# A change to a kernel

A Trainium2 kernel in raw Bass. Each change is traced through the code before it is run; then its result is given, and at the end why.

## The inputs

From the reference program:

~~~python
D_MODEL = 1024
BATCH = 1
SEQ = 512
DEPTH = 1
DEC_BATCH = 8
DEC_SEQ = 1
PAST_LEN = 2048
PAGE_SIZE = 128
MLA_HEADS = 8
D_NOPE = 128
D_ROPE = 64
D_QK = D_NOPE + D_ROPE
D_V = 128
D_LATENT = 512
ROPE_THETA = 10000.0
Q_BLOCK = 128
D_INNER = 2 * D_MODEL
SSM_HEADDIM = 64
SSM_HEADS = D_INNER // SSM_HEADDIM
SSM_GROUPS = 4
D_STATE = 128
CONV_W = 4
CONV_DIM = D_INNER + 2 * SSM_GROUPS * D_STATE
SSD_CHUNK = 128
PEER_HEADS = 8
N_KEYS = 128
N_EXPERTS = N_KEYS * N_KEYS
D_KEY = 256
PEER_TOPK = 16
TOK_BLOCK = 128
N_ADA = 6
EPS = 1e-6
IN_SPLITS = (MLA_HEADS * D_QK, D_LATENT, D_ROPE, D_INNER, CONV_DIM, SSM_HEADS, D_MODEL, D_MODEL)
IN_DIM = sum(IN_SPLITS)
IN_OFFSETS = tuple(int(v) for v in np.cumsum(IN_SPLITS)[:-1])
kernel_name = "hybrid_mla_ssd_peer_adaln_step"
~~~

The reference program's inputs, by name, type and shape:

~~~text
x_prompt: float32 [1, 512, 1024]
x_sample: float32 [8, 1, 1024]
c_prompt: float32 [1, 1024]
c_sample: float32 [8, 1024]
cache_ckv: float32 [1, 160, 128, 512]
cache_kpe: float32 [1, 160, 128, 64]
page_table: int32 [8, 16]
state_conv: float32 [1, 8, 3, 3072]
state_ssm: float32 [1, 8, 32, 64, 128]
w_ada: float32 [1, 1024, 6144]
b_ada: float32 [1, 6144]
g_mix: float32 [1, 1024]
w_in: float32 [1, 1024, 9312]
g_q: float32 [1, 192]
g_ckv: float32 [1, 512]
w_uk: float32 [1, 512, 8, 128]
w_uv: float32 [1, 512, 8, 128]
g_k: float32 [1, 192]
conv_w: float32 [1, 4, 3072]
conv_b: float32 [1, 3072]
dt_bias: float32 [1, 32]
a_log: float32 [1, 32]
d_skip: float32 [1, 32]
g_ssm: float32 [1, 2048]
w_br_a: float32 [1, 1024, 1024]
w_br_b: float32 [1, 2048, 1024]
w_out: float32 [1, 1024, 1024]
g_ffn: float32 [1, 1024]
peer_wq: float32 [1, 1024, 2048]
peer_keys1: float32 [1, 8, 128, 128]
peer_keys2: float32 [1, 8, 128, 128]
peer_u: float32 [1, 16384, 1024]
peer_v: float32 [1, 16384, 1024]
~~~

## The kernel

This version passes the check below. Parts that the changes do not touch are left out, as marked.

~~~python
from contextlib import ExitStack, contextmanager
import numpy as np
import concourse.bass as bass
from concourse import mybir
F32 = mybir.dt.float32
I32 = mybir.dt.int32
F32R = mybir.dt.float32r
U32 = mybir.dt.uint32
ALU = mybir.AluOpType
ACT = mybir.ActivationFunctionType
X = mybir.AxisListType.X
P = 128
# ... lines 13 to 15 left out
TS = 8
T = TP + TS
TT = TP // P
H = 8
NOPE, ROPE, DV, LAT = 128, 64, 128, 512
DQK = NOPE + ROPE
KL = LAT // P
PAST, PAGE = 2048, 128
NT = PAST // PAGE
DI, HD, SH, G, N = 2048, 64, 32, 4, 128
# ... lines 26 to 28 left out
CW = 4
PH, NK, DK, TK = 8, 128, 256, 16
SL = PH * TK
IN = H * DQK + LAT + ROPE + DI + CD + SH + 2 * D
EPS = 1e-6
HALF = T // 2
# ... lines 35 to 46 left out
    def sb(self, name, shape, dt=F32):
        return self.ctx.enter_context(self.nc.sbuf_tensor(f"{self.tag}_{name}", shape, dt))
# ... lines 49 to 54 left out
    before = nc.snapshot_sems()
# ... lines 56 to 82 left out
class AdaWeights:
# ... lines 84 to 92 left out
        at, n, b = self.columns[j], len(self.w), j % 2
# ... lines 94 to 108 left out
    def copy(self, act, j, ps):
# ... lines 110 to 112 left out
        act.activation(self.quarters[:, j % 2, :], ps, ACT.Copy).then_inc(self.copied, 1)
# ... lines 114 to 122 left out
def conditioned(nc, A, K, S, h_hi, h_lo, ahead, W, ps, psP, spare, held):
    with ExitStack() as ctx:
# ... lines 125 to 130 left out
        ss, ms, rms, rstd = (m.sb(n, [P, TT + 1]) for n in ("ss", "ms", "rms", "rstd"))
        mul, add = m.sb("mul", [P, KD, TS + 1]), m.sb("add", [P, KD, TS + 1])
# ... lines 133 to 145 left out
        def _(sp):
# ... lines 147 to 156 left out
            for to, of in ahead:
                sp.dma_start(to, of).then_inc(ahead_in, 16)
# ... lines 159 to 208 left out
        def _(act):
            ada.copy(act, 0, psA[:, 0, :])
            act.wait_ge(x_in, 32)
            for t, n in enumerate(tiles):
                if t:
                    act.wait_ge(summed, t)
                act.activation(squares[0:n, :], x[0:n, t, :], ACT.Square, accum_out=ss[0:n, t:t + 1]).then_inc(summed, 1)
# ... lines 216 to 219 left out
            for t, n in enumerate(tiles):
                act.activation(x[0:n, t, :], x[0:n, t, :], ACT.Copy, scale=rstd[0:n, t:t + 1]).then_inc(normed, 1)
# ... lines 222 to 225 left out
            def rounded_rows(first, end):
                for k in range(first, end):
                    act.wait_ge(h_made, k + 1)
                    act.activation(h_hi[:, k, :], xT[:, k, :], ACT.Copy).then_inc(rounded, 1)
# ... lines 230 to 232 left out
        def _(dve):
# ... lines 234 to 263 left out
            dve.tensor_scalar(ms[:, 0:TT], ss[:, 0:TT], 1.0 / D, EPS, ALU.mult, ALU.add).then_inc(meaned, 1)
            dve.tensor_scalar(ms[0:TS, TT:NT_], ss[0:TS, TT:NT_], 1.0 / D, EPS, ALU.mult, ALU.add).then_inc(meaned, 1)
            dve.wait_ge(rooted, 2)
            dve.reciprocal(rstd[:, 0:TT], rms[:, 0:TT]).then_inc(inverted, 1)
            dve.reciprocal(rstd[0:TS, TT:NT_], rms[0:TS, TT:NT_]).then_inc(inverted, 1)
# ... lines 269 to 286 left out
def lower(dve, hi, lo, x, hi_made, lo_made, value):
    dve.wait_ge(hi_made, value)
    dve.tensor_tensor(lo, x, hi.bitcast(F32), ALU.subtract).then_inc(lo_made, 1)
# ... lines 290 to 294 left out
class ProjectionWeights:
    def __init__(self, nc, n, chunks):
        self.chunks = chunks
        self.w, self.hi, self.lo = n.sb("w", [P, 2, KD, P]), n.sb("w_hi", [P, 4, KD, P], F32R), n.sb("w_lo", [P, 4, KD, P], F32R)
# ... lines 299 to 310 left out
    def round(self, pool, c):
        if c < len(self.chunks):
# ... lines 313 to 318 left out
            pool.tensor_copy(self.hi[:, c % 4], self.w[:, c % 2]).then_inc(self.rounded, 1)
# ... lines 320 to 346 left out
class AttentionInputs:
# ... lines 348 to 350 left out
        self.raw, self.sq = spaced(0), spaced(KL * T)
        self.kpeT, self.kpe_sw = n.sb("kpeT", [ROPE, T]), n.sb("kpe_sw", [ROPE, T])
# ... lines 353 to 366 left out
    def load_latents(self, sp, A, proj):
        sp.dma_start(self.raw, proj[C_CKV:C_CKV + KL].rearrange("c p t -> p c t")).then_inc(self.ckv_in, 16)
        sp.dma_start(self.g_ckv[:, :], A["g_ckv"].rearrange("l (k p) -> p (l k)", p=P), allow_slow_non_contiguous=True).then_inc(self.ckv_in, 16)
    def load_key_weights(self, sp, A, half):
        at = slice(half * KL // 2, (half + 1) * KL // 2)
        sp.dma_start(self.w_uk[:, at], A["w_uk"].rearrange("l (k p) h d -> p (l k) (h d)", p=P)[:, at]).then_inc(self.w_uk_in, 16)
    def load_rope(self, sp, A, proj):
        half = ROPE // 2
        sp.dma_start(self.kpeT[:, :], proj[C_KPE, 0:ROPE, :]).then_inc(self.rope_in, 16)
        sp.dma_start(self.kpe_sw[0:half, :], proj[C_KPE, half:ROPE, :]).then_inc(self.rope_in, 16)
        sp.dma_start(self.kpe_sw[half:ROPE, :], proj[C_KPE, 0:half, :]).then_inc(self.rope_in, 16)
        for at in (0, ROPE):
            sp.dma_start(self.cos[at:at + ROPE, :], A["rope_cos"]).then_inc(self.rope_in, 16)
            sp.dma_start(self.sin[at:at + ROPE, :], A["rope_sin"]).then_inc(self.rope_in, 16)
    def load_queries(self, sp, A, proj):
        half = ROPE // 2
        q_rows = proj.rearrange("c p t -> (c p) t")[0:H * DQK]
        heads, pairs = q_rows.rearrange("(h r) t -> r h t", h=H), q_rows.rearrange("(i e r) t -> e r i t", e=2, r=DQK)
        sp.dma_start(self.q_n[:], heads[0:NOPE]).then_inc(self.q_in, 16)
        for e in range(2):
            at = e * ROPE
            sp.dma_start(self.q_r[at:at + ROPE], pairs[e, NOPE:DQK, :, 0:TP]).then_inc(self.q_r_in, 16)
            sp.dma_start(self.q_sw[at:at + half], pairs[e, NOPE + half:DQK, :, 0:TP]).then_inc(self.q_r_in, 16)
            sp.dma_start(self.q_sw[at + half:at + ROPE], pairs[e, NOPE:NOPE + half, :, 0:TP]).then_inc(self.q_r_in, 16)
        sp.dma_start(self.w_uv, A["w_uv"].rearrange("l (k p) h d -> p (l k) (h d)", p=P)).then_inc(self.w_uv_in, 16)
    def load_samples(self, sp, A, proj):
        half = ROPE // 2
        heads = proj.rearrange("c p t -> (c p) t")[0:H * DQK].rearrange("(h r) t -> r h t", h=H)
        sp.dma_start(self.qs_r[:], heads[NOPE:DQK, :, TP:T]).then_inc(self.qs_in, 16)
        sp.dma_start(self.qs_sw[0:half], heads[NOPE + half:DQK, :, TP:T]).then_inc(self.qs_in, 16)
        sp.dma_start(self.qs_sw[half:ROPE], heads[NOPE:NOPE + half, :, TP:T]).then_inc(self.qs_in, 16)
        column = lambda ap: ap.rearrange("(p a) -> p a", a=1)
        for n, r, g in ((self.gq_n, self.gq_r, A["g_q"]), (self.gk_n, self.gk_r, A["g_k"])):
            sp.dma_start(n[:, :], column(g[0, 0:NOPE])).then_inc(self.gains_in, 16)
            for at in (0, ROPE):
                sp.dma_start(r[at:at + ROPE, :], column(g[0, NOPE:DQK])).then_inc(self.gains_in, 16)
def attention(nc, A, K, L, I, proj, oT, spare, outs, yT, g_ssm, y_sq):
    with ExitStack() as ctx:
        m = Mem(nc, ctx, "att")
        NTL = TT + 1
        ckvT = m.sb("ckvT", [P, KL, T])
        rstd = m.sb("rstd", [P, 2, HALF])
        turned_k, turned_s = m.sb("turned_k", [ROPE, T]), m.sb("turned_s", [ROPE, H, TS])
        kpe_tok, kpe_sq, kss = m.sb("kpe_tok", [P, NTL, ROPE]), m.sb("kpe_sq", [P, ROPE]), m.sb("kss", [P, NTL])
# ... lines 411 to 415 left out
        key_sq, ss, root_k, rk = m.sb("key_sq", [P, H, NOPE]), *(m.sb(k, [P, H]) for k in ("ss", "root_k", "rk"))
# ... lines 417 to 429 left out
        bank = [m.ps(f"bank{b}", [P, 512]) for b in range(8)]
# ... lines 431 to 446 left out
        def _(sp):
# ... lines 448 to 455 left out
            sp.dma_start(outs["ckv_s"][0, :, 0, :], L["ckv_new"][:, :]).then_inc(kpe_stored, 16)
# ... lines 457 to 477 left out
        def _(pe):
# ... lines 479 to 586 left out
            pe.wait_ge(latent, 1)
# ... lines 588 to 616 left out
            pe.matmul(new, I.kpeT[:, TP:T], L["q_rope"][0:ROPE, :, :].rearrange("p b h -> p (b h)"), start=False, stop=True).then_inc(new_scored, 1)
# ... lines 618 to 637 left out
        def _(act):
            def copy_weights(h):
                act.wait_ge(w_turned, h + 1)
                act.activation(w_ukT[:, h, :], bank[4 + h % 2][:, :], ACT.Copy).then_inc(w_copied, 1)
# ... lines 642 to 649 left out
            def root(t):
                n = rows(t)
                act.wait_ge(k_meaned, t + 1)
                act.activation(root_k[0:n, :], ss[0:n, :], ACT.Sqrt, scale=1.0 / DQK, bias=K["eps"][0:n, :]).then_inc(k_rooted, 1)
            def copy_values(t):
                act.wait_ge(valued, t + 1)
                act.activation(v[:, t, 0:512], bank[2][:, :], ACT.Copy)
                act.activation(v[:, t, 512:1024], bank[3][:, :], ACT.Copy).then_inc(v_copied, 1)
            def copy_latents(t):
# ... lines 659 to 662 left out
                act.activation(out, bank[7][0:rows(t), :], ACT.Copy).then_inc(c_copied, 1)
# ... lines 664 to 668 left out
            def copy_probs(h):
                for n, (b, at, w) in enumerate(((4, 0, 512), (5, 512, 512), (6, 1024, 256))):
                    act.wait_ge(p_turned, 3 * h + n + 1)
                    act.activation(probsT[:, at:at + w], bank[b][:, 0:w], ACT.Copy).then_inc(p_copied, 1)
            def keep(h):
                act.wait_ge(weighed, h + 1)
                act.activation(oT[:, h * T:h * T + TP], bank[7][:, :], ACT.Copy).then_inc(kept, 1)
# ... lines 676 to 690 left out
            act.activation(kpe_tok[:, 0:TT, :].rearrange("p t d -> p (t d)"), bank[6][:, 0:TT * ROPE], ACT.Copy).then_inc(kpe_copied, 1)
            act.activation(kpe_tok[0:TS, TT, :], bank[6][0:TS, TT * ROPE:NTL * ROPE], ACT.Copy).then_inc(kpe_copied, 1)
# ... lines 693 to 695 left out
            for t in range(NTL):
# ... lines 697 to 699 left out
                act.activation(kpe_sq[0:n, :], kpe_tok[0:n, t, :], ACT.Square, accum_out=kss[0:n, t:t + 1]).then_inc(kpe_summed, 1)
# ... lines 701 to 705 left out
            act.activation(q_sum, bank[6][:, :], ACT.Copy).then_inc(q_moved, 1)
# ... lines 707 to 731 left out
        def _(dve):
# ... lines 733 to 738 left out
            def mean(t):
# ... lines 740 to 745 left out
                dve.tensor_scalar(ss[0:n, :], ss[0:n, :], kss[0:n, t:t + 1], None, ALU.add).then_inc(k_meaned, 1)
# ... lines 747 to 768 left out
            def shares(h):
                dve.wait_ge(exped, TT * (h + 1))
                then(dve.reciprocal(share[:, :], total[:, :]))
                for q in range(TT):
                    at = slice(PACK[q], PACK[q] + (q + 1) * P)
# ... lines 774 to 776 left out
            then(dve.reciprocal(rstd[:, :, :], rstd[:, :, :]))
            for k in range(KL):
                last = dve.scalar_tensor_tensor(halves(ckvT[:, k, :]), halves(I.raw[:, k, :]), I.g_ckv[:, k:k + 1], rstd[:, :, :], ALU.mult, ALU.mult)
            last.then_inc(latent, 1)
            dve.wait_ge(I.rope_in, 112)
            for at in (0, ROPE):
                rows_ = slice(at, at + ROPE // 2)
                then(dve.tensor_scalar(I.sin[rows_, :], I.sin[rows_, :], -1.0, None, ALU.mult))
            rope(I.kpeT[:, :], I.kpe_sw[:, :], turned_k[:, :], I.cos[0:ROPE, :], I.sin[0:ROPE, :]).then_inc(k_roped, 1)
# ... lines 786 to 804 left out
            dve.scalar_tensor_tensor(L["q_rope"][0:ROPE, :, :].rearrange("p b h -> p h b"), I.qs_r[:, :, :], gg_r[0:ROPE, :], rs[0:ROPE, :, :], ALU.mult, ALU.mult)
# ... lines 806 to 814 left out
            for j in range(2):
                dve.wait_ge(s_turned, j + 1)
                for k in range(KL):
                    last = dve.tensor_copy(L["q_lat"][:, k, :, 4 * j:4 * j + 4].rearrange("p b g -> p g b"),
# ... lines 819 to 835 left out
            then(dve.tensor_tensor(L["new"][:, :, :], bank[2][0:TS, 0:TS * H].rearrange("p (b h) -> p b h", h=H),
                                   rk[0:TS, :].unsqueeze(1).to_broadcast([TS, TS, H]), ALU.mult))
            dve.tensor_tensor(L["new"][:, :, :], L["new"][:, :, :], mask[:, :, :], ALU.add).then_inc(newed, 1)
# ... lines 839 to 854 left out
def convolution(nc, A, K, S, W, FIRST, h_hi, h_lo, proj, outs, psP, ps):
    with ExitStack() as ctx:
        m = Mem(nc, ctx, "cnv")
        NB = 3
        params = m.sb("params", [P, KC, NP])
        raw, y = m.sb("raw", [P, NB, CW - 1 + T]), m.sb("y", [P, NB, T])
# ... lines 861 to 878 left out
        def _(pool):
            pool.memset(raw[:, :, 0:CW - 1], 0.0).then_inc(padded, 1)
# ... lines 881 to 892 left out
        def _(pe):
            def turn_rows(c):
# ... lines 895 to 897 left out
                pe.transpose(psR[:, c // 4 % 2, (c % 4) * P:(c % 4 + 1) * P], raw[:, c % NB, TP:], K["ident"][:, :]).then_inc(rows_turned, 1)
# ... lines 899 to 905 left out
        def _(act):
# ... lines 907 to 909 left out
            for c in range(KC + 1):
                if c < KC:
# ... lines 912 to 917 left out
                    act.activation(raw[:, s, CW - 1:].rearrange("p (s t) -> p s t", s=2), ps[:, c % 2, :, 0:HALF], ACT.Copy).then_inc(drained, 1)
                    act.wait_ge(drained, c + 1)
                    act.activation(y[:, s, 0:TP], raw[:, s, 0:TP], ACT.Identity, scale=params[:, c, NR:NR + 1],
# ... lines 921 to 926 left out
                if c and c % 4 == 0:
                    g = c // 4 - 1
                    cols = slice(g * 512, (g + 1) * 512)
# ... lines 930 to 934 left out
            act.activation(S["dt_raw"][:, :].rearrange("p (s t) -> p s t", s=2), ps[0:SH, KC % 2, :, 0:HALF], ACT.Copy).then_inc(drained, 1)
            act.activation(y[ROPE:P, 0, :].rearrange("p (s t) -> p s t", s=2), ps[ROPE:P, KC % 2, :, 0:HALF], ACT.Copy).then_inc(drained, 1)
# ... lines 937 to 939 left out
        def _(dve):
# ... lines 941 to 947 left out
            for c in range(KC):
# ... lines 949 to 951 left out
                for t in range(1, CW):
                    tap = params[:, c, NR + t:NR + t + 1]
                    dve.scalar_tensor_tensor(y[:, s, 0:TP], raw[:, s, t:t + TP], tap, y[:, s, 0:TP], ALU.mult, ALU.add)
                    held_t = params[:, c, t:NR:CW - 1] if t < CW - 1 else raw[:, s, CW - 1 + TP:]
# ... lines 956 to 967 left out
def prompt_scan(nc, A, K, S, W, FIRST, h_hi, h_lo, proj, acs_dram, outs, shared, I, ps):
# ... lines 969 to 971 left out
    with ExitStack() as ctx:
# ... lines 973 to 983 left out
        bank = [m.ps(f"bank{b}", [P, 512]) for b in range(4)]
# ... lines 985 to 1007 left out
        TOKENS, CB, Y, GROWTH, USES = 0, 5, 6, 10, 14
# ... lines 1009 to 1054 left out
        def _(pool):
            for n in range(2, GATES):
                W.round(pool, FIRST + n)
            for to, of in PAIRED[:BY_POOL]:
                pool.wait_ge(squared, max(z_order.index(to), z_order.index(of)) + 1)
                pool.tensor_tensor(z_of[to], z_of[to], z_of[of], ALU.add).then_inc(paired, 1)
            pool.wait_ge(paired, BY_POOL)
        @block.tensor
        def _(pe):
# ... lines 1064 to 1068 left out
            for c in range(TT):
                at = slice(c * P, (c + 1) * P)
# ... lines 1071 to 1084 left out
                for q in range(4):
# ... lines 1086 to 1090 left out
                    for h in range(8 * q, 8 * q + 8):
                        to = bank_of(c, Y + q)[HD * (h % 2):HD * (h % 2) + HD, (h // 2 % 4) * P:(h // 2 % 4 + 1) * P]
                        last = pe.matmul(to, x_tok[:, h * HD:(h + 1) * HD], seg[:, h, :], start=True, stop=(c == 0))
                        if c:
                            last = pe.matmul(to, state[:, h * HD:(h + 1) * HD], ce[:, h, :], start=False, stop=True)
# ... lines 1096 to 1111 left out
        def _(act):
            def drain(n):
# ... lines 1114 to 1116 left out
                act.activation(out[:, n % 2].rearrange("p (s t) -> p s t", s=2), ps_of(n)[:, :, 0:HALF], ACT.Copy).then_inc(drained, 1)
# ... lines 1118 to 1123 left out
            for c in range(TT):
                for q in range(5):
# ... lines 1126 to 1130 left out
                    act.activation(x_tok[:, q * 512:(q + 1) * 512] if q < 4 else b_tok[:, :], bank_of(c, TOKENS + q)[:, :], ACT.Copy).then_inc(copied, 1)
# ... lines 1132 to 1153 left out
            act.activation(I.sq, I.raw, ACT.Square).then_inc(I.raw_sq, 1)
# ... lines 1155 to 1157 left out
        def _(dve):
# ... lines 1159 to 1169 left out
            for c in range(TT):
                at = slice(c * P, (c + 1) * P)
# ... lines 1172 to 1230 left out
            for to, of in PAIRED[BY_POOL:]:
                dve.wait_ge(squared, max(z_order.index(to), z_order.index(of)) + 1)
                dve.tensor_tensor(z_of[to], z_of[to], z_of[of], ALU.add).then_inc(paired_last, 1)
            dve.wait_ge(paired_last, KI // 2 - BY_POOL)
        return [z_of[to] for to, _ in PAIRED]
def sample_scan(nc, A, K, S, W, FIRST, h_hi, h_lo, proj, acs_dram, outs, I, ps):
    ORDER = 9
    with ExitStack() as ctx:
# ... lines 1239 to 1249 left out
        NB = 2
# ... lines 1251 to 1275 left out
        def _(act):
# ... lines 1277 to 1282 left out
            for c, chunk in enumerate(CHUNKS):
# ... lines 1284 to 1286 left out
                act.activation(out[:, c % 2].rearrange("p (s t) -> p s t", s=2), ps_of(c)[:, :, 0:HALF], ACT.Copy if chunk < C_Z else ACT.Silu).then_inc(drained, 1)
# ... lines 1288 to 1293 left out
                if c == TURN + 3:
                    act.wait_ge(acs_stored, 16)
                    for q in range(4):
                        heads = slice(q * SH // G, (q + 1) * SH // G)
# ... lines 1298 to 1350 left out
        def _(dve):
# ... lines 1352 to 1389 left out
            for b in range(TS):
# ... lines 1391 to 1396 left out
                for g in range(G):
                    ks = slice(4 * g, 4 * g + 4)
# ... lines 1399 to 1404 left out
                for g in range(G):
                    ks = slice(4 * g, 4 * g + 4)
# ... lines 1407 to 1416 left out
def merge(nc, A, K, proj, x, x_lo, mT, parts, ada_dram):
    with ExitStack() as ctx:
# ... lines 1419 to 1451 left out
        def _(pe):
            def branch(c, outs, first, ks):
                pe.wait_ge(W.lowered, c + 1)
                for k in range(KD):
                    if c < 3:
                        pe.wait_ge(lowered, KD * c + k + 1)
                    for out, cols in outs:
                        last = products(pe, out, (W.hi[:, c % 4, k, :], W.lo[:, c % 4, k, :]), (x_hi[:, ks + k, cols], x_lo[:, ks + k, cols]),
                                        first and k == 0, not first and k == KD - 1 or ks == KI and k == KD - 1)
                last.then_inc(W.multiplied, 1)
            for d in range(KD):
                b = d % 2
                halves = [(psB[:, b, s, 0:HALF], slice(s * HALF, (s + 1) * HALF)) for s in range(2)]
                if d >= 2:
                    pe.wait_ge(used, d - 1)
                branch(3 * d, [(psA[:, b, :], slice(0, TP))], True, KI)
# ... lines 1468 to 1476 left out
        def _(act):
# ... lines 1478 to 1485 left out
            def round_x(first, end):
                for k in ORDER[first:end]:
                    act.activation(x_hi[:, k, 0:width(k)], x[:, k, 0:width(k)], ACT.Copy).then_inc(rounded, 1)
# ... lines 1489 to 1502 left out
        def _(dve):
# ... lines 1504 to 1507 left out
            def split_x(first, end):
                for n, k in enumerate(ORDER[first:end]):
                    at = slice(0, width(k))
# ... lines 1511 to 1535 left out
GS = 4
# ... lines 1537 to 1543 left out
PAGES = TS * NT
QW = H
WX = QW + H * NOPE + QW
# ... lines 1547 to 1557 left out
    s2, v, at, at_f, cand, cand2, best, j, part, part_f, hot, picked, exps, total, count = (find[k] for k in (
        "s2", "v", "at", "at_f", "cand", "cand2", "best", "j", "part", "part_f", "hot", "picked", "exps", "total", "count"))
# ... lines 1560 to 1608 left out
def experts(nc, A, K, L, parts, shared, D_, outs):
    with ExitStack() as ctx:
        m = Mem(nc, ctx, "mix")
        h2, gate2 = m.sb("h2", [P, 2, D]), m.sb("gate2", [P, D])
        ids, gate = m.sb("ids", [P, TT, SL], I32), m.sb("gate", [P, TT, SL])
        dots, coef = m.sb("dots", [P, 2, SL]), m.sb("coef", [P, 2, SL])
        sc = m.sb("sc", [P, UNITS, 2, NK])
        find = search_buffers(m)
        ss2, ms2, rms2, rstd2 = (m.sb(n, [P, TT]) for n in ("ss2", "ms2", "rms2", "rstd2"))
        ss, kss, raw = m.sb("ss", [P, 2, NT, H]), m.sb("kss", [P, 2, NT]), m.sb("raw", [P, 2, NT, H])
        rstd, s = m.sb("rstd", [P, NT, H]), m.sb("s", [P, NT + 1, 32])
        top, top_row, diag8 = m.sb("top", [P, H]), m.sb("top_row", [H, 1]), m.sb("diag8", [H, H])
# ... lines 1621 to 1626 stand in the diff
        s_s = m.sb("s_s", [P, 2, NK])
        ids_s, gate_s = m.sb("ids_s", [P, TK], I32), m.sb("gate_s", [P, TK])
        ids_half, gate_half = m.sb("ids_half", [P, EXTRA], I32), m.sb("gate_half", [P, EXTRA])
# ... lines 1630 to 1641 left out
        with ExitStack() as middle:
# ... lines 1643 to 1646 left out
            ckvT, kpeT = e.sb("ckvT", [P, 2, KL, P]), e.sb("kpeT", [2 * ROPE, 2, P])
# ... lines 1648 to 1667 left out
        keys_s = shared[:, 0:2048].rearrange("p (s h n) -> p s h n", s=2, h=PH)
        keysT_s = shared[:, 2048:4096].rearrange("p (j n) -> p j n", j=2 * PH)
        pair = [m.ps(f"pair{b}", [P, 2, 512]) for b in range(4)]
        bank = [pair[b // 2][:, b % 2, :] for b in range(8)]
        psT, psK, psN, psO = bank[0], bank[1], (bank[2], bank[3], bank[4]), bank[5]
        acc = pair[3][:, :, :].rearrange("p c n -> p (c n)")
        S = m.sem
        x_in, x1_stored, wo_in = [S(f"x_in{t}") for t in range(TT)], [S(f"x1_stored{b}") for b in range(2)], [S(f"wo_in{j}") for j in range(4)]
        half_normed = S("half_normed")
        gate1p_in, res_summed, x1_made, mul_made = S("gate1p_in"), S("res_summed"), S("x1_made"), S("mul_made")
# ... lines 1678 to 1684 left out
        u_in, u_used = [S(f"u_in{k}") for k in range(UR)], [S(f"u_used{k}") for k in range(UR)]
        v_in, v_used = [S(f"v_in{k}") for k in range(VR)], [S(f"v_used{k}") for k in range(VR)]
# ... lines 1687 to 1693 stand in the diff
             "lowered", "exped_p", "sums_made", "sums_spread", "shared", "weighed", "o_copied", "o_turned", "o_made"))
        (uv_in, a_in, out_in, gate1_in, scale_in, shift_in, muls_made, x1s_in, wqs_in, keyss_in, gate2s_in) = (S(n) for n in (
# ... lines 1696 to 1709 left out
        score_of = lambda unit: sc[:, unit]
        page_rows = lambda r: ckv[:, r, :] if r < NPG - SHARED else ckv_shared[:, r - (NPG - SHARED), :]
        ring = lambda g: (g + NPG - SHARED) % NPG
        rope_rows = lambda g: o_raw[:, g * ROPE:(g + 1) * ROPE] if g < SHARED else kpe[:, ring(g), :]
        rope_pair = lambda g: o_raw[:, g * ROPE:(g + 2) * ROPE] if g < SHARED else kpe[:, ring(g):ring(g) + 2, :].rearrange("p r c -> p (r c)")
        w_out_k = lambda k: (w_out_lo if k < KD // 2 else w_out_hi)[:, k % (KD // 2), :]
        wo_k = lambda k: (w_lo if k < KD // 2 else w_hi)[:, k % (KD // 2), :]
        FIRST = 3
        steps = [(h, (0,)) for h in range(FIRST)] + [(h, tuple(range(TT))) for h in range(FIRST, PH)] + [(h, tuple(range(1, TT))) for h in range(FIRST)]
        score_groups = [[[t for t in tiles if t // 2 == c] for c in range(2) if any(t // 2 == c for t in tiles)] for _, tiles in steps]
# ... lines 1720 to 1728 left out
        end = [page_slot[(q + 1) * NT - 1] + PAGE_LAG for q in range(TS)]
# ... lines 1730 to 1750 left out
        def _(sp):
# ... lines 1752 to 1792 left out
            sp.wait_ge(res_summed, 2 * TT)
            sp.dma_start(wx[:, :, QW:QW + H * NOPE], heads("w_uk")).then_inc(wx_in, 16)
            def load_page(g):
# ... lines 1796 to 1802 stand in the diff
                if n >= len(steps) - 4:
                    for g in range(2 * (n - len(steps) + 4), 2 * (n - len(steps) + 4) + 2):
                        load_page(g)
            sp.wait_ge(scored, len(steps))
            for g in range(SHARED, PAGES):
                if g >= NPG:
                    sp.wait_ge(weighed, (g - NPG) // NT + 1)
# ... lines 1810 to 1840 left out
        def _(pool):
            def hold(sem, value):
                pool.wait_ge(sem, value)
                pool.sem_inc(held, 1)
            pool.iota(find["count_i"][:, :], pattern=[[1, TK]], base=0, channel_multiplier=0).then_inc(counted, 1)
            pool.memset(s[:, :, :], 0.0).then_inc(zeroed, 1)
# ... lines 1847 to 1852 stand in the diff
                    pool.memset(q_wide[:, :, :, :], 0.0).then_inc(wide_zeroed, 1)
                if x < NSLOT + EXTRA:
                    if x % TK == 0 and x < NSLOT:
# ... lines 1856 to 1870 left out
        def _(pe):
# ... lines 1872 to 1892 left out
            def choose(n):
                tiles = steps[n][1]
                cols = slice(tiles[0] * P, (tiles[-1] + 1) * P)
# ... lines 1896 to 1898 left out
                to = bank[5 if n < FIRST else 1]
                for side in range(2):
                    last = pe.transpose(to[:, side * P:(side + 1) * P], keys[:, n % 2, side, :], K["ident"][:, :])
# ... lines 1902 to 1932 left out
            def turn(g):
# ... lines 1934 to 1939 left out
                if g % 2 == 0:
                    after(pe, rope_copied, g // 2)
                    pe.transpose(psK[:, 0:P], rope_pair(g), K["ident"][:, :]).then_inc(rope_turned, 1)
            def page_bank(g, j):
                b, odd = g // NT, g // NT % 2
                lo, hi = ((QW * odd, 392), (392, 776), (776, WX - QW * (1 - odd)))[j]
                if j == 0:
                    if g % NT == 0:
                        pe.wait_ge(q_set, b + 1)
# ... lines 1949 to 1965 stand in the diff
                pe.wait_ge(v_in[x % VR], 16 * (x // VR + 1))
                pe.wait_ge(weighted_s, k // GS + 1)
                if k == 0:
# ... lines 1969 to 1981 left out
            for x in range(XEND):
# ... lines 1983 to 1993 left out
                for q in ending(x, 12):
                    pe.wait_ge(exped_p, q + 1)
                    pe.wait_ge(shared, q + 1)
                    for t in range(NT):
                        to = psO[32 * (t % 4):32 * (t % 4) + 32, :]
                        pe.matmul(to, s[:, t, :], page_rows(ring(q * NT + t)), start=(t < 4), stop=(t >= NT - 4 and t % 4 != 0), skip_group_check=True)
                    pe.matmul(psO[0:32, :], s[0:TS, NT, :], L["ckv_new"][:, :], start=False, stop=True, skip_group_check=True).then_inc(weighed, 1)
# ... lines 2001 to 2013 left out
                if TAIL <= x < TAIL + 4:
# ... lines 2015 to 2018 left out
                    for h in range(2 * (x - TAIL), 2 * (x - TAIL) + 2):
                        for k in range(KL):
                            last = pe.matmul(bank[2][:, h * TS:(h + 1) * TS], w_uv[:, k, h * DV:(h + 1) * DV], L["o_lat"][:, :, k * H + h],
# ... lines 2022 to 2024 left out
                def quarter_product(to, x_s, w, c, used):
                    for k in range(KD):
                        last = pe.matmul(to[WIDE * (k % 4):WIDE * (k % 4) + WIDE, :], x_s[:, k, :], w(k)[:, c * 512:(c + 1) * 512], start=(k < 4), stop=(k >= 4), skip_group_check=True)
                    last.then_inc(used, 1)
                def turn_quarters(to, c, done):
                    for d in range(4):
                        last = pe.matmul(to[:, d * TS:(d + 1) * TS], quarters[c][:, d * P:(d + 1) * P], sel[:, :], start=True, stop=True)
# ... lines 2032 to 2088 left out
        def _(act):
# ... lines 2090 to 2097 left out
            def keys_copy(n):
                act.wait_ge(keys_turned, n + 1)
                after(act, scored, n - 1)
                act.activation(keysT[:, n % 2].rearrange("p s n -> p (s n)"), bank[5 if n < FIRST else 1][:, 0:2 * P], ACT.Copy).then_inc(keys_copied, 1)
            def queries_copy(n):
                w = len(steps[n][1]) * P
                after(act, scored, n)
                for side in range(2):
                    act.wait_ge(q_summed, 2 * n + side + 1)
                    act.activation(qT[:, side, 0:w], bank[2 + side][:, 0:w], ACT.Copy).then_inc(q_copied, 1)
            def scores_copy(n):
# ... lines 2109 to 2112 left out
                for ts in score_groups[n]:
                    lo, c = ts[0], ts[0] // 2
                    cols = slice(lo % 2 * 2 * NK, (lo % 2 + len(ts)) * 2 * NK)
                    act.activation(score_rows[:, lo:lo + len(ts), h], bank[4 + c][:, cols].rearrange("p (t s n) -> p t s n", t=len(ts), s=2), ACT.Copy).then_inc(s_copied, 1)
            def rows_copy(t):
                for c in range(2):
                    act.wait_ge(h2_turned, 2 * t + c + 1)
                    act.activation(h2T[:, 4 * c:4 * c + 4, t * P:(t + 1) * P], bank[2 + c][:, :].rearrange("p (k n) -> p k n", k=4), ACT.Copy).then_inc(h2_copied, 1)
# ... lines 2121 to 2131 left out
            def page_copy(g):
                act.wait_ge(turned, g + 1)
                after(act, keyed, 3 * (g - 1))
                act.activation(ckvT[:, g % 2].rearrange("p k n -> p (k n)"), psT, ACT.Copy).then_inc(copied, 1)
                if g % 2 == 0:
                    act.wait_ge(rope_turned, g // 2 + 1)
                    act.activation(kpeT[:, g // 2 % 2, :], psK[:, 0:P], ACT.Copy).then_inc(rope_copied, 1)
            def page_squares(g, j):
                b, t, odd = g // NT, g % NT, g // NT % 2
                if j == 0:
                    after(act, meaned, b - 1)
                    after(act, drained, 3 * g)
                    act.activation(kpe_sq[:, :], rope_rows(g), ACT.Square, accum_out=kss[:, b % 2, t:t + 1])
                act.wait_ge(keyed, 3 * g + j + 1)
                for h in range(3 * j, min(3 * j + 3, H)):
                    at = (QW if j == 0 else 0) + (h - 3 * j) * NOPE
                    last = act.activation(psN[j][:, at:at + NOPE], psN[j][:, at:at + NOPE], ACT.Square, accum_out=ss[:, b % 2, t, h:h + 1])
                if j == 2 * odd:
                    last = act.activation(raw[:, b % 2, t, :], psN[0][:, 0:QW] if not odd else psN[2][:, 256:256 + QW], ACT.Copy)
                last.then_inc(drained, 1)
            for x in range(XEND):
                if x % GS == GS - 1 and x < NSLOT:
                    half, at = x // SL % 2, x % SL - (GS - 1)
                    act.wait_ge(u_used[x % UR], x // UR + 1)
                    act.activation(coef[:, half, at:at + GS], dots[:, half, at:at + GS], ACT.Gelu).then_inc(gelued, 1)
# ... lines 2157 to 2168 left out
                if x == 30:
                    for b in range(2):
                        act.activation(wx[:, :, 0:QW] if b == 0 else wx[:, :, WX - QW:WX], L["q_lat"][:, :, b, :], ACT.Copy).then_inc(q_set, 1)
# ... lines 2172 to 2175 left out
                if x in page_at:
# ... lines 2177 to 2179 left out
                    if g % NT == 1 and 2 <= g // NT + 1 < TS:
                        b = g // NT + 1
                        act.wait_ge(keyed, 3 * NT * (b - 1))
                        act.activation(wx[:, :, 0:QW] if b % 2 == 0 else wx[:, :, WX - QW:WX], L["q_lat"][:, :, b, :], ACT.Copy).then_inc(q_set, 1)
                for q in ending(x, 1):
                    act.wait_ge(meaned, q + 1)
                    act.activation(rstd[:, :, :], rstd[:, :, :], ACT.Sqrt, scale=1.0 / DQK, bias=K["eps"][:, :]).then_inc(rooted, 1)
# ... lines 2187 to 2189 left out
                for q in ending(x, 13):
                    act.wait_ge(weighed, q + 1)
                    act.activation(o_raw[:, :], psO, ACT.Copy).then_inc(o_copied, 1)
# ... lines 2193 to 2206 left out
                if x == TAIL + 4:
                    act.wait_ge(valued, 1)
                    act.activation(oT_s[:, :, 0:TS], bank[2][:, 0:H * TS].rearrange("p (h b) -> p h b", h=H), ACT.Copy).then_inc(oTs_copied, 1)
                for c in range(2):
                    if x == TAIL + 6 + c:
                        act.wait_ge(a_used, c + 1)
                        act.activation(quarters[c][:, :], bank[c][:, :], ACT.Copy).then_inc(a_copied, 1)
                    if x == TAIL + 12 + c:
                        act.wait_ge(out_used, c + 1)
                        act.activation(quarters[c][:, :], bank[c][:, :], ACT.Copy).then_inc(out_copied, 1)
# ... lines 2217 to 2222 left out
                if x == TAIL + 24:
                    act.wait_ge(turned_s, 1)
                    act.activation(h2T_s[:, :, 0:TS], bank[2][:, 0:KD * TS].rearrange("p (k b) -> p k b", k=KD), ACT.Copy).then_inc(h2Ts_copied, 1)
                if TAIL + 25 <= x < TAIL + 29:
                    c = x - TAIL - 25
                    act.wait_ge(keyss_turned, c + 1)
                    act.activation(keysT_s[:, 4 * c:4 * c + 4, :], bank[c % 2][:, :].rearrange("p (j n) -> p j n", j=4), ACT.Copy).then_inc(keyss_copied, 1)
                if TAIL + 26 <= x < TAIL + 30:
# ... lines 2231 to 2233 left out
                    act.activation(quarters[c % 2][:, :], bank[4 - c % 2][:, :], ACT.Copy).then_inc(wqs_copied, 1)
                if x == TAIL + 32:
                    act.wait_ge(qs_summed, 4)
                    act.wait_ge(wide_zeroed, 1)
                    for side in range(2):
                        for at in (0, PH * TS):
                            act.activation(q_wide[:, side, :, at:at + TS], bank[2][:, P:P + 2 * PH * TS].rearrange("p (h s b) -> p s h b", h=PH, s=2)[:, side], ACT.Copy).then_inc(qs_spread, 1)
                if x == TAIL + 36:
                    act.wait_ge(ss_scored, 2)
                    act.activation(s_s[:, :, :], bank[3][:, 0:2 * NK].rearrange("p (s n) -> p s n", s=2), ACT.Copy).then_inc(ss_copied, 1)
# ... lines 2244 to 2250 left out
            for c in range(2):
                cols = slice(c * 512, (c + 1) * 512)
# ... lines 2253 to 2257 left out
        def _(dve):
# ... lines 2259 to 2262 left out
            dve.tensor_copy(newpad[0:TS, :, :], L["new"][:, :, :])
# ... lines 2264 to 2273 left out
            def norm(t):
                to = h2[:, t, :] if t < 2 else xt[t % 2]
# ... lines 2276 to 2280 left out
                then(dve.scalar_tensor_tensor(to, xt[t % 2], rstd2[:, t:t + 1], mul2, ALU.mult, ALU.mult))
                dve.tensor_tensor(to, to, add2, ALU.add).then_inc(normed, 1)
            dve.wait_ge(gate1p_in, 16)
            dve.wait_ge(x_in[0], 16)
            for c in range(2):
                cols = slice(c * 512, (c + 1) * 512)
# ... lines 2287 to 2296 left out
            for c in range(2):
                cols = slice(c * 512, (c + 1) * 512)
# ... lines 2299 to 2332 left out
            for x in range(XEND):
# ... lines 2334 to 2337 left out
                        residual(t)
                    if x == NORM_AT[t]:
                        norm(t)
# ... lines 2341 to 2346 stand in the diff
                    after(dve, weighed, q)
                    dve.tensor_tensor(s[:, 0:NT, 0:H], raw[:, q % 2], rstd[:, :, :], ALU.mult)
                    then(dve.tensor_copy(s[:, NT, 0:H], newpad[:, q, :]))
                    dve.tensor_reduce(top[:, :], s[:, :, 0:H].rearrange("p t h -> p h t"), X, ALU.max).then_inc(topped, 1)
                for q in ending(x, 6):
                    dve.wait_ge(top_turned, q + 1)
                    then(dve.tensor_reduce(top_row[:, :], psO[0:H, 0:P], X, ALU.max))
                    dve.tensor_scalar(diag8[:, :], K["ident"][0:H, 0:H], top_row[:, :], None, ALU.mult).then_inc(diag8_made, 1)
                for q in ending(x, 8):
                    dve.wait_ge(top_spread, q + 1)
                    dve.tensor_tensor(s[:, :, 0:H], s[:, :, 0:H], psO[:, 128:128 + H].unsqueeze(1).to_broadcast([P, NT + 1, H]), ALU.subtract).then_inc(lowered, 1)
# ... lines 2358 to 2363 left out
                for q in ending(x, 19):
                    dve.wait_ge(o_turned, q + 1)
                    dve.wait_ge(shared, q + 1)
                    dve.tensor_tensor(L["o_lat"][:, q, :].rearrange("p (k h) -> p k h", h=H), psO[:, 0:KL * H].rearrange("p (k h) -> p k h", h=H),
# ... lines 2368 to 2406 left out
                if x == SAMPLE_SEARCH + PARTS // 2:
                    dve.wait_ge(found, PARTS * (UNITS + 1))
                    for lo, hi, cols in ((0, P // 2, slice(0, EXTRA)), (P // 2, P, slice(EXTRA, TK))):
                        dve.tensor_copy(ids_half[lo:hi, :], ids_s[lo:hi, cols]).then_inc(halved, 1)
                        then(dve.tensor_copy(gate_half[lo:hi, :], gate_s[lo:hi, cols]))
# ... lines 2412 to 2423 left out
                if x >= GS + 1 and (x - GS - 1) % GS == 0:
                    g = (x - GS - 1) // GS
                    half, at = g * GS // SL % 2, g * GS % SL
                    if g < NSLOT // GS:
# ... lines 2428 to 2430 left out
                        dve.tensor_tensor(coef[:, half, at:at + GS], coef[:, half, at:at + GS], gate[:, g * GS // SL, at:at + GS], ALU.mult).then_inc(weighted, 1)
# ... lines 2432 to 2445 left out
            for c in range(2):
                cols = slice(c * 512, (c + 1) * 512)
# ... lines 2448 to 2450 left out
def step(nc, A, outs, D_):
    with ExitStack() as whole:
# ... lines 2453 to 2455 left out
        L = {"q_lat": m.sb("q_lat", [P, KL, TS, H]), "q_rope": m.sb("q_rope", [2 * ROPE, TS, H]), "new": m.sb("new", [TS, TS, H]),
# ... lines 2457 to 2459 left out
        with ExitStack() as front:
# ... lines 2461 to 2496 left out
            with ExitStack() as part:
                part.enter_context(own_semaphores(nc))
                Mem(nc, part, "mla").sb("place", [P, INPUTS_PLACE])
                attention(nc, A, K, L, I, D_["proj"], oT, S["x"][:, KI:KC, :], outs, S["x"][:, 0:KI, :], S["g_ssm"], y_sq)
            merge(nc, A, K, D_["proj"], S["x"], x_lo, shared[:, :].rearrange("p (k t) -> p k t", k=KD), parts, D_["ada"])
        with ExitStack() as part:
            part.enter_context(own_semaphores(nc))
            experts(nc, A, K, L, parts, shared, D_, outs)
def copies(nc, tag, pairs, name):
    with ExitStack() as ctx:
# ... lines 2507 to 2509 left out
        def _(sp):
            for to, of in pairs:
                sp.dma_start(to, of).then_inc(done, 16)
            sp.wait_ge(done, 16 * len(pairs))
def store(nc, tag, pairs):
    copies(nc, tag, [(to, of[:]) for to, of in pairs], "stored")
def load(nc, tag, pairs):
    copies(nc, tag, [(to[:], of) for to, of in pairs], "loaded")
# ... lines 2518 to 2523 left out
def rope_tables():
    half = ROPE // 2
    pos = np.concatenate([np.arange(TP), np.full(TS, PAST)]).astype(np.float32)
    inv = (10000.0 ** (-np.arange(half) / half)).astype(np.float32)
# ... lines 2528 to 2551 left out
~~~

## The check

Each version is built for the chip and then run in the instruction-level simulator with its race detector on. The run must end, and the outputs must be finite and agree with the reference within bounds. A version can fail by a data race, a semaphore race, a deadlock, NaN or inf, wrong values, a read of memory that it has not written, or a refusal by the build. The simulator fills memory that was never written with NaN and refuses most reads of bytes that still belong to an earlier tile. The race detector takes semaphore waits and drains, with what follows from them, as order. Queue order serves between TensorE's matmuls and transposes, except in the row-tile case below; on another engine it does not order a compute instruction's write after an earlier compute instruction's read, whatever the distance. It also counts as data races, when nothing orders them, two engines on one PSUM bank and 32-partition quadrant, reads included; two matmuls from different row tiles of one tiling mode into one bank and quadrant; and two Pool instructions in which different Q7 cores both read or both write the same 16 partitions, the cores being counted from each operand's start partition. A wait on an engine's compute instruction covers its earlier compute instructions. Most reads of SBUF or PSUM bytes last written under another tensor's name are refused, padding included.

## Change 1, to the kernel above

~~~diff
--- before.py
+++ after.py
@@ -1615,12 +1615,13 @@
         sc = m.sb("sc", [P, UNITS, 2, NK])
         find = search_buffers(m)
         ss2, ms2, rms2, rstd2 = (m.sb(n, [P, TT]) for n in ("ss2", "ms2", "rms2", "rstd2"))
-        ss, kss, raw = m.sb("ss", [P, 2, NT, H]), m.sb("kss", [P, 2, NT]), m.sb("raw", [P, 2, NT, H])
+        ss, kss, raw = m.sb("ss", [P, 2, NT, H]), m.sb("kss", [P, 2, NT]), m.sb("raw", [P, 2, NT // 2, 4, H])
         rstd, s = m.sb("rstd", [P, NT, H]), m.sb("s", [P, NT + 1, 32])
         top, top_row, diag8 = m.sb("top", [P, H]), m.sb("top_row", [H, 1]), m.sb("diag8", [H, H])
         part_sum, share, o_raw = m.sb("part_sum", [P, H]), m.sb("share", [P, H]), m.sb("o_raw", [P, LAT])
         newpad, sel, kpe_sq = m.sb("newpad", [P, TS, H]), m.sb("sel", [P, H]), m.sb("kpe_sq", [P, ROPE])
         table = m.sb("table", [1, PAGES], I32)
+        q_pair = m.sb("q_pair", [2 * ROPE, TS, 2, H])
         mine, mineT = m.sb("mine", [P, TS]), m.sb("mineT", [TS, P // TS, TS])
         oT_s, mT_s, h2T_s = m.sb("oT_s", [P, H, WIDE]), m.sb("mT_s", [P, KD, WIDE]), m.sb("h2T_s", [P, KD, WIDE])
         ss_s, ms_s, rms_s, rstd_s = (m.sb(n, [TS, 1]) for n in ("ss_s", "ms_s", "rms_s", "rstd_s"))
@@ -1687,7 +1688,7 @@
         gelued, weighted, x1b_in, y_made, y_stored, h2_in, held = (S(n) for n in (
             "gelued", "weighted", "x1b_in", "y_made", "y_stored", "h2_in", "held"))
         page_in = [S(f"page_in{r}") for r in range(NPG // 4)]
-        rope_turned, rope_copied, rope_spread = S("rope_turned"), S("rope_copied"), S("rope_spread")
+        rope_turned, rope_copied, rope_spread, pair_zeroed = S("rope_turned"), S("rope_copied"), S("rope_spread"), S("pair_zeroed")
         (turned, copied, keyed, drained, q_set, meaned, rooted, topped, top_turned, diag8_made, top_spread, lowered, exped_p,
          sums_made, sums_spread, shared, weighed, o_copied, o_turned, o_made) = (S(n) for n in (
              "turned", "copied", "keyed", "drained", "q_set", "meaned", "rooted", "topped", "top_turned", "diag8_made", "top_spread",
@@ -1712,6 +1713,9 @@
         ring = lambda g: (g + NPG - SHARED) % NPG
         rope_rows = lambda g: o_raw[:, g * ROPE:(g + 1) * ROPE] if g < SHARED else kpe[:, ring(g), :]
         rope_pair = lambda g: o_raw[:, g * ROPE:(g + 2) * ROPE] if g < SHARED else kpe[:, ring(g):ring(g) + 2, :].rearrange("p r c -> p (r c)")
+        latent = lambda b: raw[:, b % 2, :, 2:4, :] if b % 2 == 0 else raw[:, b % 2, :, 0:4:3, :]
+        turned_part = lambda b: raw[:, b % 2, :, 0:2, :] if b % 2 == 0 else raw[:, b % 2, :, 1:3, :]
+        by_pair = lambda ap: ap.rearrange("p (n e) h -> p n e h", e=2)
         w_out_k = lambda k: (w_out_lo if k < KD // 2 else w_out_hi)[:, k % (KD // 2), :]
         wo_k = lambda k: (w_lo if k < KD // 2 else w_hi)[:, k % (KD // 2), :]
         FIRST = 3
@@ -1796,7 +1800,9 @@
                 page = sp.value_load(table[0:1, g:g + 1], min_val=0, max_val=A["cache_ckv"].shape[1] - 1)
                 sp.dma_start(page_rows(ring(g)), A["cache_ckv"][0, bass.ds(page, 1)].rearrange("a p c -> (a p) c")).then_inc(page_in[ring(g) // 4], 16)
                 sp.dma_start(rope_rows(g), A["cache_kpe"][0, bass.ds(page, 1)].rearrange("a p c -> (a p) c")).then_inc(page_in[ring(g) // 4], 16)
-            sp.dma_start(L["q_rope"][ROPE:2 * ROPE], L["q_rope"][0:ROPE]).then_inc(rope_spread, 16)
+            sp.wait_ge(pair_zeroed, 1)
+            for e in range(2):
+                sp.dma_start(q_pair[e * ROPE:(e + 1) * ROPE, :, e, :], L["q_rope"][0:ROPE]).then_inc(rope_spread, 16)
             sp.wait_ge(table_in, 16)
             for n in range(5, len(steps)):
                 query_weights(n)
@@ -1847,6 +1853,7 @@
             pool.memset(newpad[:, :, :], NEG).then_inc(zeroed, 1)
             for tile in (oT_s, mT_s, h2T_s):
                 pool.memset(tile[:, :, :], 0.0).then_inc(zeroed, 1)
+            pool.memset(q_pair[:, :, :, :], 0.0).then_inc(pair_zeroed, 1)
             for x in range(NSLOT + EXTRA + BEHIND):
                 if x == TAIL + 8:
                     hold(weighed, TS)
@@ -1949,17 +1956,17 @@
                     if g == 0:
                         pe.wait_ge(wx_in, 16)
                         pe.wait_ge(s_copied, scores_before[-1])
-                        pe.wait_ge(rope_spread, 16)
+                        pe.wait_ge(rope_spread, 32)
                     pe.wait_ge(copied, g + 1)
                     pe.wait_ge(rope_copied, g // 2 + 1)
                 after(pe, drained, 3 * (g - 1) + j + 1)
-                to = psN[j][:, QW * odd * (j == 0):QW * odd * (j == 0) + hi - lo]
+                start = 0 if j else 2 * QW + QW * odd
+                to = psN[j][:, start:start + hi - lo]
+                if j == 2 * odd and g % 2 == 0:
+                    pe.matmul(psN[0][:, 0:2 * QW] if not odd else psN[2][:, 256 + QW:256 + 3 * QW], kpeT[:, g // 2 % 2, :],
+                              q_pair[:, b, :, :].rearrange("p e h -> p (e h)"), start=True, stop=True)
                 for k in range(KL):
                     last = pe.matmul(to, ckvT[:, g % 2, k, :], wx[:, k, lo:hi], start=(k == 0), stop=(k == KL - 1))
-                    if k == 0 and j == 2 * odd:
-                        half = slice(ROPE * (g % 2), ROPE * (g % 2) + ROPE)
-                        pe.matmul(psN[0][:, 0:QW] if not odd else psN[2][:, 256:256 + QW], kpeT[half, g // 2 % 2, :], L["q_rope"][half, b, :],
-                                  start=False, stop=False)
                 last.then_inc(keyed, 1)
             def expert_row(k):
                 x = NSLOT + k
@@ -2144,10 +2151,12 @@
                     act.activation(kpe_sq[:, :], rope_rows(g), ACT.Square, accum_out=kss[:, b % 2, t:t + 1])
                 act.wait_ge(keyed, 3 * g + j + 1)
                 for h in range(3 * j, min(3 * j + 3, H)):
-                    at = (QW if j == 0 else 0) + (h - 3 * j) * NOPE
+                    at = (3 * QW if j == 0 else 0) + (h - 3 * j) * NOPE
                     last = act.activation(psN[j][:, at:at + NOPE], psN[j][:, at:at + NOPE], ACT.Square, accum_out=ss[:, b % 2, t, h:h + 1])
                 if j == 2 * odd:
-                    last = act.activation(raw[:, b % 2, t, :], psN[0][:, 0:QW] if not odd else psN[2][:, 256:256 + QW], ACT.Copy)
+                    lo = (2 * QW if g % 2 else 0) if not odd else 256
+                    to = raw[:, b % 2, t // 2].rearrange("p e h -> p (e h)")[:, 3 * QW * (g % 2):3 * QW + QW * (g % 2)]
+                    last = act.activation(to, psN[j][:, lo:lo + (1 if g % 2 else 3) * QW], ACT.Copy)
                 last.then_inc(drained, 1)
             for x in range(XEND):
                 if x % GS == GS - 1 and x < NSLOT:
@@ -2341,11 +2350,12 @@
                 for q in ending(x, 0):
                     dve.wait_ge(drained, 3 * NT * (q + 1))
                     dve.tensor_tensor(rstd[:, :, :], ss[:, q % 2], kss[:, q % 2].unsqueeze(2).to_broadcast([P, NT, H]), ALU.add).then_inc(meaned, 1)
+                    then(dve.tensor_tensor(latent(q), latent(q), turned_part(q), ALU.add))
                 for q in ending(x, 3):
                     dve.wait_ge(rooted, q + 1)
                     then(dve.reciprocal(rstd[:, :, :], rstd[:, :, :]))
                     after(dve, weighed, q)
-                    dve.tensor_tensor(s[:, 0:NT, 0:H], raw[:, q % 2], rstd[:, :, :], ALU.mult)
+                    dve.tensor_tensor(by_pair(s[:, 0:NT, 0:H]), latent(q), by_pair(rstd[:, :, :]), ALU.mult)
                     then(dve.tensor_copy(s[:, NT, 0:H], newpad[:, q, :]))
                     dve.tensor_reduce(top[:, :], s[:, :, 0:H].rearrange("p t h -> p h t"), X, ALU.max).then_inc(topped, 1)
                 for q in ending(x, 6):
~~~

### Trace

1. The hunks, in order.
- `raw` grows from `[P, 2, 16, 8]` to `[P, 2, 8, 4, 8]`: four slots of H for each page pair.
- New SBUF tensor `q_pair` of shape `[128, 8, 2, 8]`.
- New semaphore `pair_zeroed`.
- New views `latent`, `turned_part` and `by_pair` on `raw`, `s` and `rstd`.
- SP: waits for `pair_zeroed`, then two DMAs from `L["q_rope"][0:ROPE]` into `q_pair`, each adding 16 to `rope_spread`.
- Pool: a memset of `q_pair` increments `pair_zeroed`.
- PE `page_bank`: `rope_spread` wait becomes 32, the columns of `psN[0]` shift, and the rope matmul becomes one full-K matmul per pair with `start=True, stop=True`, issued before the latent matmuls.
- ACT `page_squares`: `at` moves to `3 * QW`, and the copy into `raw` takes 3 or 1 slots.
- DVE: one added add of `turned_part` into `latent`, and the multiply reads `latent(q)`.

2. Is `q_pair` written before it is read, and in order? The memset covers all of it. SP waits on `pair_zeroed` 1, then writes partitions 0:64 at e=0 and 64:128 at e=1. PE waits for `rope_spread` 32, the full count of both DMAs. The memset comes before Pool's `for x` loop with no wait in front of it in the printed lines, so SP's wait closes no cycle. The dropped copy into `L["q_rope"][64:128]` was read only by the removed matmul among the printed lines of `experts`. The `pair_zeroed` and `rope_spread` waits close this question.

3. What does the rope matmul compute? `rope_pair(g)` is [128 tokens, 128], so `kpeT[:, g // 2 % 2, :]` holds page g on rows 0:64 and page g+1 on rows 64:128. `q_pair[:, b]` is block diagonal, [128, 16]. Output columns 0:8 are the rope scores of page g, and columns 8:16 are those of page g+1. Both operands are SBUF float32 starting at partition 0, and the output is PSUM. `rope_copied` at `g // 2 + 1` is awaited at j=0, ahead of j=0 and j=2 in the PE queue.

4. Column layout, with QW=8 and WX=1040.
- Even b, j=0: lo=0, hi=392, start=16, `to` = 16:408. Latent scores land at 16:24, heads from 24, matching `at = 3 * QW`. Rope goes to 0:16.
- Odd b, j=0: lo=8, width 384, start=24, `to` = 24:408, heads from 24 again.
- j=1: 0:384, unchanged.
- j=2, odd b: 776:1040 gives width 264; heads 0:256, latent scores 256:264. Rope goes to 264:280.
All ranges are disjoint and below column 512.

5. Does the second `start=True` in one bank harm the rope result? The Trainium skill, "PSUM — Partial Sum Buffer", states that a first matmul clears the written-bits of the bank, not the data, and that unwritten bytes stay readable. It warns about two groups open at once in one bank. Here the rope group is a single matmul, closed before k=0 starts, and nothing accumulates onto columns 0:16 or 264:280 afterwards. The latent group runs k=0..3 with nothing in between. Both are full 128-row matmuls, so queue order serves. The rope data survives.

6. Ordering of the bank. The rope matmul follows `after(pe, drained, 3 * (g - 1) + j + 1)`, so ACT has finished page g-1 in `psN[j]`. `keyed` is incremented by the k=3 matmul, which covers the earlier rope matmul. ACT waits for `keyed` at `3 * g + j + 1` before the copy. For g=0, j=0 the wait is 1; for g=16, j=2 it is 51; for g=127, j=2 it is 384, with no rope matmul since g is odd.

7. The copy into `raw`.
- g=0 (b=0, t=0): lo=0, source 0:24, `to` = 0:24; slots 0,1,2 = rope page 0, rope page 1, latent page 0.
- g=1: lo=16, source 16:24, `to` = 24:32; slot 3 = latent page 1.
- g=16 (b=1): lo=256, source 256:280, slots 0,1,2 = latent, rope even, rope odd.
- g=17 and g=127: source 256:264 into slot 3.
NT=16 is even, so g and t share parity. Every slot of every pair is written. For even b, `latent` = slots 2:4 and `turned_part` = 0:2. For odd b, `0:4:3` = slots 0 and 3, and `turned_part` = 1:3. Each page receives its own rope term. The shapes are [128, 8, 2, 8] on all operands, and `by_pair` maps t = 2n+e in the same way. The values agree.

8. The added DVE add against its neighbours. It follows `dve.wait_ge(drained, 3 * NT * (q + 1))`, so ACT's copies for batch q are complete. It is wrapped in `then(...)`, whose definition is left out; its use after `reciprocal` marks it as the same-engine wait, which stands between the add and the multiply at `ending(x, 3)`. The earlier DVE read of this half of `raw`, the multiply for q-2, is covered through `drained`, `meaned` and that chain. Both SBUF inputs start at partition 0.

9. Is ACT's overwrite of `raw[:, b % 2]` ordered after the add? ACT's release is `after(act, meaned, b - 1)`, reached by the `rstd` add of batch q = b-2. The new add is issued after that increment, so `meaned` at q+1 does not cover it. The unchanged multiply reading `raw` for q has the same position, later still, so a second path has to be found in the printed lines.

10. Is there a second path? ACT's printed `ending(x, 1)` waits on `meaned` only. The multiply is followed by the `topped` increment, which leads through `lowered`, `exped_p` and `weighed` to `act.wait_ge(weighed, q + 1)` at `ending(x, 13)`; PE waits for `exped_p` at `ending(x, 12)`. A wait on a DVE instruction covers its earlier ones, so any such wait for q covers the add of q, which precedes the multiply of q in the DVE queue. ACT's first write to that half for q+2 is the copy at g = 16(q+2), behind all 16 pages of batch q+1. The slot positions `page_slot` and `PAGE_LAG` are left out. Sixteen pages take at least 16 slots if `page_at` holds one page per slot, against offsets 12 and 13 after `end[q]`. ACT also has a wait before that: `meaned` at q+2 for batch q+3 is not needed here. The printed lines show no unordered pair that is certain, and the first ACT write still falls on the same trip, t=0 and j=2·odd, as before.

11. Counts and space. `keyed`, `drained`, `meaned` and `topped` keep their increments: three, three, one and one per unit. Growth is 1024 bytes for `raw` plus 512 for `q_pair` per partition; the total cannot be formed from the printed lines. One more semaphore is taken.

12. Weighing. Layout, values, written bytes and semaphore counts all close. No fault follows from the printed lines. The riskiest new access is the in-place DVE add on `raw`, closed in front by `dve.wait_ge(drained, 3 * NT * (q + 1))` and behind by `then(...)` and the `topped` chain that reaches ACT before its next write. The smaller risk is 1.5 KiB more SBUF. The forecast is that this version passes.

Verdict before the run: it passes the check (chance of passing: 80 in 100).

### Result

The version passed the check. It also gave the right result on a Trainium2 chip.

## Why change 1 passed

A near version failed with a data race:

~~~text
PsumBankConflict: PSUM bank conflict (core 0): DVE READ(mix_pair0) and the earlier PE WRITE(mix_pair0) both use PSUM bank 1, partitions 0-31, and nothing orders them: the earlier instruction is PE instruction #6265 and engine DVE is only synchronized with PE instructions through #6247.
Prior Instruction I-19001 :  PE Matmult wait:S[mix_rope_copied]>=9 out=[dt.float32@mix_pair0_set+512:[[1024, 128], [1, 128]]] in=[dt.float32@all_ident_set:[[128, 128], [1, 128]], dt.float32@pag_kpe_set+640:[[1536, 128], [1, 128]]] start_tensor_calc=True stop_tensor_calc=True is_transpose=True tile_size=(128, 128) tile_position=(0, 0)  update:S[mix_rope_turned]++1
[cut]
~~~

From that version to this one (the hunks that bear on the fault; 4 others are left out):

~~~diff
--- before.py
+++ after.py
@@ -1672,5 +1672,4 @@
         bank = [pair[b // 2][:, b % 2, :] for b in range(8)]
         psT, psK, psN, psO = bank[0], bank[1], (bank[2], bank[3], bank[4]), bank[5]
-        rope_of = lambda b: psK[:, P + b % 2 * NT * H:P + (b % 2 + 1) * NT * H].rearrange("p (t h) -> p t h", t=NT)
         acc = pair[3][:, :, :].rearrange("p c n -> p (c n)")
         S = m.sem
@@ -1955,17 +1957,16 @@
                         pe.wait_ge(wx_in, 16)
                         pe.wait_ge(s_copied, scores_before[-1])
+                        pe.wait_ge(rope_spread, 32)
                     pe.wait_ge(copied, g + 1)
+                    pe.wait_ge(rope_copied, g // 2 + 1)
                 after(pe, drained, 3 * (g - 1) + j + 1)
-                to = psN[j][:, QW * odd * (j == 0):QW * odd * (j == 0) + hi - lo]
+                start = 0 if j else 2 * QW + QW * odd
+                to = psN[j][:, start:start + hi - lo]
+                if j == 2 * odd and g % 2 == 0:
+                    pe.matmul(psN[0][:, 0:2 * QW] if not odd else psN[2][:, 256 + QW:256 + 3 * QW], kpeT[:, g // 2 % 2, :],
+                              q_pair[:, b, :, :].rearrange("p e h -> p (e h)"), start=True, stop=True)
                 for k in range(KL):
                     last = pe.matmul(to, ckvT[:, g % 2, k, :], wx[:, k, lo:hi], start=(k == 0), stop=(k == KL - 1))
                 last.then_inc(keyed, 1)
-                if j == 1 and g % 2 == 0:
-                    t = g % NT
-                    if g == 0:
-                        pe.wait_ge(rope_spread, 32)
-                    pe.wait_ge(rope_copied, g // 2 + 1)
-                    pe.matmul(rope_of(b)[:, t:t + 2, :].rearrange("p t h -> p (t h)"), kpeT[:, g // 2 % 2, :], q_pair[:, b, :, :].rearrange("p e h -> p (e h)"),
-                              start=True, stop=True).then_inc(roped, 1)
             def expert_row(k):
                 x = NSLOT + k
@@ -2151,8 +2152,10 @@
                 act.wait_ge(keyed, 3 * g + j + 1)
                 for h in range(3 * j, min(3 * j + 3, H)):
-                    at = (QW if j == 0 else 0) + (h - 3 * j) * NOPE
+                    at = (3 * QW if j == 0 else 0) + (h - 3 * j) * NOPE
                     last = act.activation(psN[j][:, at:at + NOPE], psN[j][:, at:at + NOPE], ACT.Square, accum_out=ss[:, b % 2, t, h:h + 1])
                 if j == 2 * odd:
-                    last = act.activation(raw[:, b % 2, t, :], psN[0][:, 0:QW] if not odd else psN[2][:, 256:256 + QW], ACT.Copy)
+                    lo = (2 * QW if g % 2 else 0) if not odd else 256
+                    to = raw[:, b % 2, t // 2].rearrange("p e h -> p (e h)")[:, 3 * QW * (g % 2):3 * QW + QW * (g % 2)]
+                    last = act.activation(to, psN[j][:, lo:lo + (1 if g % 2 else 3) * QW], ACT.Copy)
                 last.then_inc(drained, 1)
             for x in range(XEND):
@@ -2348,11 +2351,10 @@
                     dve.wait_ge(drained, 3 * NT * (q + 1))
                     dve.tensor_tensor(rstd[:, :, :], ss[:, q % 2], kss[:, q % 2].unsqueeze(2).to_broadcast([P, NT, H]), ALU.add).then_inc(meaned, 1)
-                    dve.wait_ge(roped, NT // 2 * (q + 1))
-                    then(dve.tensor_tensor(raw[:, q % 2], raw[:, q % 2], rope_of(q), ALU.add))
+                    then(dve.tensor_tensor(latent(q), latent(q), turned_part(q), ALU.add))
                 for q in ending(x, 3):
                     dve.wait_ge(rooted, q + 1)
                     then(dve.reciprocal(rstd[:, :, :], rstd[:, :, :]))
                     after(dve, weighed, q)
-                    dve.tensor_tensor(s[:, 0:NT, 0:H], raw[:, q % 2], rstd[:, :, :], ALU.mult)
+                    dve.tensor_tensor(by_pair(s[:, 0:NT, 0:H]), latent(q), by_pair(rstd[:, :, :]), ALU.mult)
                     then(dve.tensor_copy(s[:, NT, 0:H], newpad[:, q, :]))
                     dve.tensor_reduce(top[:, :], s[:, :, 0:H].rearrange("p t h -> p h t"), X, ALU.max).then_inc(topped, 1)
~~~

The weak spot is which PSUM bank holds the pair's rope scores and which engine reads them. The deciding rule is in the Trainium skill, "PSUM — Partial Sum Buffer": two engines must not use one bank and quadrant at once, even at different columns.

The near version wrote the scores to `rope_of(b)`, columns 128 to 384 of `psK`, and DVE read them after `dve.wait_ge(roped, NT // 2 * (q + 1))`. `psK` is `bank[1]`, the second half of `pair[0]`, offset 512 in the message. By the message, DVE is synchronized with PE only through #6247. The conflicting write, #6265, waits on `rope_copied` at 9, so it is `pe.transpose(psK[:, 0:P], rope_pair(g), ...)` at g = 18, a page of the next batch. The read is likely the add of `rope_of(q)` for q = 0; its lines are cut.

Here the rope matmul writes spare columns of `psN[0]` (0:16) or `psN[2]` (264:280). `after(pe, drained, 3 * (g - 1) + j + 1)` keeps it behind ACT's previous use of that bank, and `act.wait_ge(keyed, 3 * g + j + 1)` keeps ACT's copy behind it. DVE adds from `raw` in SBUF. In the kernel above and here, `psK`'s printed reader in the page loop is ACT's `page_copy`, ordered by `rope_turned` and `rope_copied`. The chip run gave the right result.

The trace in hindsight. The forecast was right. Step 6 decided it: `drained` before the rope matmul and `keyed` after it close the bank; steps 5 and 7 close the values. Step 9 calls the multiply unchanged, but the diff rewrites its operands; only its place is kept. Step 10 speaks of a wait before ACT's first write for batch q+2, but the `meaned` wait at q+2 that it names belongs to batch q+3 and comes after that write. Step 12 ranked the DVE add on `raw` as riskiest, while the near version's fault concerns the PSUM placement that step 6 covered. Step 8 rested on the left-out `then`, step 10 on the left-out `page_slot`, `PAGE_LAG` and a guess of one page per slot, step 11 on an unformed total. The pass settles, for the checker, the order of ACT's overwrite of `raw` after the add, and that 1536 more bytes fit.

To carry over. When a matmul output is moved into free columns of a PSUM bank, list every engine that touches that bank and check that the reader is ordered against all of them, later TensorE writes to other columns included.
